# A change to a kernel

A Trainium2 kernel in raw Bass. Each change is traced through the code before it is run; then its result is given, and at the end why.

## The inputs

From the reference program:

~~~python
D_MODEL = 1024
BATCH = 1
SEQ = 1024
DEPTH = 1
D_MIX = D_MODEL
HEAD_DIM = 64
D_HYENA = D_MIX // 2
D_FOURIER = D_MIX - D_HYENA
N_HYENA_HEADS = D_HYENA // HEAD_DIM
N_FOURIER_GROUPS = D_FOURIER // HEAD_DIM
N_MIX_HEADS = N_HYENA_HEADS + N_FOURIER_GROUPS
D_IN_PROJ = 3 * D_HYENA + D_FOURIER
SHORT_CONV = 3
FILTER_EMB = 33
FILTER_BANDS = (FILTER_EMB - 1) // 2
FILTER_ORDER = 64
N_INNER_MLPS = 2
DECAY_FAST_PCT = 0.3
DECAY_SLOW_PCT = 1.5
DECAY_TARGET = 1e-2
N_GROUPS = 4
EXPERTS_PER_GROUP = 8
N_EXPERTS = N_GROUPS * EXPERTS_PER_GROUP
TOP_K = 2
D_EXPERT = D_MODEL // 2
MOE_BLOCK = 128
EPS = 1e-6
CHUNK = 64
BAND_CHUNKS = 9
ATTN_HEADS = 8
ATTN_WIDTH = ATTN_HEADS * HEAD_DIM
POOL_WINDOWS = (2, 4, 8, 16)
POOL_GROUPS = len(POOL_WINDOWS)
POOL_WIDTH = D_MODEL // 2
POOL_GROUP_DIM = POOL_WIDTH // POOL_GROUPS
MAX_REL_DIST = 256
N_REL = 2 * MAX_REL_DIST + 1
D_FF = 2816
CONV_WIDTH = 3
N_BRANCH = 2
_drawn_inputs = setup_inputs
def setup_inputs(seed=0):
    out = dict(first_inputs(seed))
    for name, value in second_inputs(seed + 1).items():
        if name != "x":
            out[name + "_2"] = value
    return out
def setup_inputs(seed=0):
    import zlib
    import numpy as np
    out = dict(_drawn_inputs(seed))
    spreads = {}
    factors = {'f_b_in': 3.695,
     'f_freq': 3.945,
     'b_group': 5.377,
     'b_router': 4.203,
     'b_gate_2': 8.0,
     'rel_bias_2': 6.346,
     'conv_b_2': 6.838}
    for name, (base, spread) in spreads.items():
        noise = np.random.default_rng([zlib.crc32(name.encode()), seed]).standard_normal(out[name].shape)
        drawn = base * np.exp(spread * noise) if base else spread * noise
        out[name] = jnp.asarray(drawn.astype(out[name].dtype))
    for name, factor in factors.items():
        out[name] = (out[name] * factor).astype(out[name].dtype)
    return out
~~~

## The kernel

This version passes the check below. Parts that the changes do not touch are left out, as marked.

~~~python
from contextlib import ExitStack, contextmanager
import numpy as np
import concourse.bass as bass
from concourse import mybir
ALU = mybir.AluOpType
ACT = mybir.ActivationFunctionType
AX_X = mybir.AxisListType.X
F32 = mybir.dt.float32
I32 = mybir.dt.int32
F32R = mybir.dt.float32r
P = 128
SEQ = 1024
D = 1024
TT = SEQ // P
KT = D // P
BANK = 512
EPS = 1e-6
D_HYENA = 512
# ... lines 19 to 24 stand in the diff
HALF = SEQ // 2
JT = HALF // P
TWO_PI = 2.0 * np.pi
QUART = HALF // 2
# ... lines 29 to 61 left out
KEYS = BAND + CHUNK
KEY_TILES = KEYS // P
REL = 256
EXT = P + KEYS - 1
WINDOWS = (2, 4, 8, 16)
D_FF = 2816
FT = D_FF // P
# ... lines 69 to 82 left out
def col(params, name, i, rows=P):
    at, n = COLS[name]
# ... lines 85 to 88 left out
        self.sem = sem
# ... lines 90 to 103 left out
class SplitRing:
# ... lines 105 to 116 left out
    def load(self, engine, s, use, source, first=False):
# ... lines 118 to 120 left out
    def high(self, act, s, use, first=False):
# ... lines 122 to 124 left out
        self.nc.scalar.activation(self.high_part[:, s], self.place(s, use), ACT.Copy).then_inc(self.high_done[s], 1)
# ... lines 126 to 133 left out
class WideProduct:
    def __init__(self, nc, m, mem, name, xT, weight, raw, raw_in, ps):
        def sb(part, shape):
            return mem.enter_context(nc.sbuf_tensor(f"{name}_{part}", shape, F32R))
        self.nc, self.xT, self.weight, self.raw, self.ps = nc, xT, weight, raw, ps
# ... lines 139 to 149 left out
    def weight_high(self, act, k):
        act.wait_ge(self.raw_in[k], 16)
        self.nc.scalar.activation(self.w[0][:, k, :], self.raw[k], ACT.Copy).then_inc(self.w_high, 1)
# ... lines 153 to 181 left out
def quarter_rows(A, n, a):
    rows = A["half_tables"][n, a * 2 * P:(a + 1) * 2 * P, 0:QUART]
# ... lines 184 to 212 left out
def project_first(nc, m, A, hT, filt):
    with ExitStack() as mem:
        sem = m.sem
# ... lines 216 to 222 left out
        ps = mem.enter_context(nc.psum_tensor("proj_ps", [P, PAIRS, 2, BANK], F32))
# ... lines 224 to 232 left out
        squares = filt.lag_sum[:, 0:2, :].rearrange("p h c -> p (h c)")
        sums, rms, rstd = (mem.enter_context(nc.sbuf_tensor(f"norm1_{part}", [P, TT], F32)) for part in ("sums", "rms", "rstd"))
# ... lines 235 to 238 left out
        rstd_done = sem("norm1_rstd_done")
# ... lines 240 to 248 left out
        def _(sp):
# ... lines 250 to 271 left out
            for par in range(2):
                for phase in range(2):
                    at = 4 * par + 2 * phase
                    rows = A["decay"][par * HALF:(par + 1) * HALF, :].rearrange("(a p s) c -> p s a c", p=P, s=2)
                    sp.dma_start(filt.decay[:, at:at + 2, :], rows[:, phase, :, :]).then_inc(filt.decay_in, 16)
# ... lines 277 to 283 left out
        def _(pe):
# ... lines 285 to 312 left out
            def taps(n):
# ... lines 314 to 318 left out
                rows = slice(n % 2 * F_ORDER, (n % 2 + 1) * F_ORDER)
# ... lines 320 to 351 left out
        def _(act):
            def leave(t):
                act.wait_ge(full_done, t + 1)
                nc.scalar.activation(hT[0][:, :, t * P:(t + 1) * P], full[:, t % 2, :, :], ACT.Copy).then_inc(high_done, 1)
            act.wait_ge(m.eps_set, 1)
            for t in range(TT):
# ... lines 358 to 360 left out
                nc.scalar.activation(squares, x[:, t, :], ACT.Square, accum_out=sums[:, t:t + 1]).then_inc(summed, 1)
# ... lines 362 to 392 left out
        def _(pool):
# ... lines 394 to 399 left out
            for t in range(TT):
                pool.wait_ge(high_done, t + 1)
                here = slice(t * P, (t + 1) * P)
# ... lines 403 to 411 left out
        def _(dve):
# ... lines 413 to 450 left out
            nc.vector.memset(m.eps[:], EPS).then_inc(m.eps_set, 1)
            dve.wait_ge(params_in, 16)
            for t in range(TT):
                dve.wait_ge(rms_done, t + 1)
                nc.vector.reciprocal(rstd[:, t:t + 1], rms[:, t:t + 1]).then_inc(rstd_done, 1)
                dve.wait_ge(rstd_done, t + 1)
                if t >= 2:
                    dve.wait_ge(turned, t - 1)
                nc.vector.tensor_scalar(scaled[:, t % 2, :], x[:, t, :], rstd[:, t:t + 1], None, ALU.mult).then_inc(scaled_done, 1)
# ... lines 460 to 465 left out
            for c in range(COUNT):
# ... lines 467 to 470 left out
                if c >= 3 * HT:
# ... lines 472 to 475 left out
                    if c == SIZE_AFTER + 1:
                        dve.wait_ge(filt.size_mm, 1)
                        at, n = COLS["f_bias"]
                        nc.vector.reciprocal(m.inv_size[:], filter_ps[:, 0, 0:HT])
# ... lines 480 to 499 left out
def transform_mixes(nc, m, A, filt):
    with ExitStack() as mem:
        def sb(name, shape, dt=F32):
            return mem.enter_context(nc.sbuf_tensor(name, shape, dt))
        sem = m.sem
        SLOTS = 4
        pair = sb("pair", [P, 2 * P])
        znat = sb("znat", [P, 2 * JT, D_HYENA])
        U = sb("U", [P, 2, 2, JT, BANK])
        folded = sb("folded", [P, 2, HT, 2, QUART])
# ... lines 510 to 516 stand in the diff
        even_part = flat[:, 0:4 * SEQ].rearrange("p (g f c) -> p g f c", g=2, c=BANK)
        odd_part = folded[:].rearrange("p a h q n -> p a (h q n)").rearrange("p g (f c) -> p g f c", c=BANK)
        V = flat.rearrange("p (g r f c) -> p g r f c", g=2, r=4, c=BANK)
# ... lines 520 to 526 stand in the diff
        lag_sum, lag_dif, spec_table = filt.lag_sum, filt.lag_dif, filt.table
        lag_neg = chan[:, 0, :, :, :].rearrange("p a h n -> p a (h n)").rearrange("p a (b n) -> p a b n", b=2)
        spec_even = chan[:, 1, :, :, :].rearrange("p a h n -> p a (h n)").rearrange("p a (b n) -> p (a b) n", b=2)
        spec_later = znat[:, 0:2, :]
# ... lines 531 to 547 left out
        mid_kept = sem("mid_kept")
# ... lines 549 to 554 stand in the diff
        mixed = sem("mix_mixed")
# ... lines 556 to 558 left out
        rstd_done = sem("head_rstd_done")
        rstd_high_done = sem("head_rstd_high_done")
        rstd_split = sem("head_rstd_split")
        spread_mm = sem("head_spread_mm")
        normed = sem("head_normed0")
# ... lines 564 to 567 left out
        SQUARED = tuple(range(HT, KT)) + tuple(range(HT))
        block = mem.enter_context(nc.Block())
        def table_tile(n):
# ... lines 571 to 577 left out
            return A["back_tables"][par, trig, f * P:(f + 1) * P, h * QUART:(h + 1) * QUART]
        def place(n):
            here = table[:, n % SLOTS, :]
            if n >= BACK:
                return here[:, 0:QUART]
            return here.rearrange("p (s f) -> p s f", s=2) if n < DFT else here
# ... lines 584 to 588 left out
        def _(sp):
            for n in range(N_TILES):
                if n >= SLOTS:
                    sp.wait_ge(tab_used, n - SLOTS + 1)
                sp.dma_start(place(n), table_tile(n)).then_inc(tab_in[n % SLOTS], 16)
# ... lines 594 to 603 stand in the diff
        @block.tensor
        def _(pe):
# ... lines 606 to 700 left out
            for f in range(2):
                pe.wait_ge(v_done, f + 1)
                for h in range(2):
                    for par in range(2):
                        for trig in range(2):
                            n = BACK + f * 8 + h * 4 + par * 2 + trig
                            arrived(n)
                            for phase in range(2):
                                at = (2 * phase + par) * P
                                for c in range(HT):
                                    last = nc.tensor.matmul(ps[:, HT * h + c, at:at + P],
                                                            V[:, trig, par + 2 * phase, f, c * P:(c + 1) * P],
                                                            table[:, n % SLOTS, phase:QUART:2],
                                                            start=(f == 0 and par == 0 and trig == 0 and phase == 0),
                                                            stop=(f == 1 and par == 1 and trig == 1 and phase == 1))
                            last.then_inc(tab_used, 1)
# ... lines 717 to 739 stand in the diff
        def _(act):
            def keep_chan(n):
                act.wait_ge(chan_mm, n + 1)
                par, a = n // 2, n % 2
                nc.scalar.activation(chan[:, par, a, :, :].rearrange("p (b c) n -> p b (c n)", b=2),
                                     ps[:, 2 * a:2 * a + 2, :], ACT.Copy).then_inc(chan_kept, 1)
            for n in range(2 * JT):
                act.wait_ge(z_turned, n + 1)
                nc.scalar.activation(znat[:, n, :], ps[:, n % 4, :], ACT.Copy).then_inc(z_kept, 1)
            for g in range(4):
# ... lines 750 to 753 left out
                nc.scalar.activation(later[:, g % 2], ps[:, at:at + 2, :], ACT.Copy).then_inc(later_kept, 1)
            act.wait_ge(filt.lags_done, 2 * JT)
            for trig, data in enumerate((lag_sum, lag_dif)):
                nc.scalar.activation(lag_neg[:, trig, :, :], data[:, 2 * JT - 2:2 * JT, :], ACT.Copy, scale=-1.0) \
                    .then_inc(neg_done, 1)
            for trig in range(2):
# ... lines 760 to 762 left out
                nc.scalar.activation(spec_later, ps[:, 2:4, :], ACT.Copy).then_inc(spec_later_kept, 1)
# ... lines 764 to 769 left out
            for i in range(2):
                nc.scalar.activation(mids[:, i, :], ps[:, 4, 0:HT], ACT.Copy, scale=float((1 - 2 * i) / np.sqrt(SEQ * HEAD))).then_inc(mid_kept, 1)
            act.wait_ge(mid_kept, 2)
            act.wait_ge(tab_used, DFT + 4)
            for c in range(HT):
                for i in range(2):
                    nc.scalar.activation(four_low[:, c, i:HALF:2], ps[:, 4 + c, i:HALF:2], ACT.Identity,
                                         bias=mids[:, i, c:c + 1]).then_inc(four_kept, 1)
            act.wait_ge(tab_used, DFT + 8)
            nc.scalar.activation(four_high, ps[:, 0:4, :], ACT.Copy).then_inc(four_kept, 1)
            def square(h, c):
# ... lines 781 to 812 stand in the diff
            for trig, op in enumerate((ALU.add, ALU.subtract)):
                last = nc.gpsimd.tensor_tensor(folded[:, trig, :, 0, 1:QUART], given[:, :, 2:HALF:2],
# ... lines 815 to 821 left out
        def _(dve):
# ... lines 823 to 825 left out
            for g in range(4):
                par, trig = g // 2, g % 2
                dve.wait_ge(later_kept, g + 1)
                here, other = ps[:, 4 * (g % 2):4 * (g % 2) + 2, :], later[:, g % 2]
                into = odd_part if par else even_part
                nc.vector.tensor_tensor(into[:, trig, 0:2, :], here, other, ALU.add)
                if par:
                    nc.vector.tensor_tensor(into[:, 1 - trig, 2:4, :], here, other, ALU.subtract).then_inc(split_done, 1)
                else:
                    first, second = (other, here) if trig else (here, other)
# ... lines 836 to 883 left out
            for h in range(2):
                dve.wait_ge(tab_used, BACK + 8 + 4 * (h + 1))
                for c in range(HT):
                    x0 = by_residue(c, h)
# ... lines 888 to 907 stand in the diff
            return mem.enter_context(nc.sbuf_tensor(name, shape, dt))
        sem = m.sem
# ... lines 910 to 916 stand in the diff
        x_rest = sb("mix_rest", [P, 2, KT, P], F32R)
        sums = sb("norm2_sums", [P, TT])
# ... lines 919 to 923 left out
        squares = raw[:, 4, :]
        g_row = raw[:, 5, :]
        ps_w = mem.enter_context(nc.psum_tensor("w_out_ps", [P, 2, 2, BANK], F32))
        ps_t = mem.enter_context(nc.psum_tensor("norm2_ps", [P, 2, BANK], F32))
        ps_l = mem.enter_context(nc.psum_tensor("logit_ps", [P, BANK], F32))
        ps_m = mem.enter_context(nc.psum_tensor("head_mean_ps", [P, BANK], F32))
# ... lines 930 to 933 left out
        spread_banks = (ps_t[:, 0, :], ps_t[:, 1, :], ps_m[:], ps_l[:])
        g_in = sem("norm2_gamma_in")
        rstd_done = sem("head_rstd_done2")
        rstd_high_done = sem("head_rstd_high_done2")
        rstd_split = sem("head_rstd_split2")
        spread_mm = sem("head_spread_mm2")
        normed = sem("head_normed")
# ... lines 941 to 987 left out
                                    g_col[:].unsqueeze(2).to_broadcast([P, KT, NL]), ALU.mult).then_inc(router_scaled, 1)
# ... lines 989 to 1004 stand in the diff
                if t >= 2:
                    pe.wait_ge(added, t - 1)
                for k in range(KT):
                    if t == 0:
                        pe.wait_ge(w_rest_done, k + 1)
# ... lines 1010 to 1019 stand in the diff
                        turn(t - 1)
                    for half in range(2):
                        cols = slice(half * BANK, (half + 1) * BANK)
# ... lines 1023 to 1025 left out
            def turn(t):
                pe.wait_ge(added, t + 1)
# ... lines 1028 to 1041 stand in the diff
                H = P // 2
# ... lines 1043 to 1046 left out
            def logits(t):
# ... lines 1048 to 1054 stand in the diff
                    .then_inc(router.logit_mm, 1)
            tile_product(0)
            across(0, 0)
# ... lines 1058 to 1068 left out
        def _(act):
            def weight_high(k):
                act.wait_ge(m.w_out_in[k], 16)
# ... lines 1072 to 1078 stand in the diff
                act.wait_ge(added, t + 1)
# ... lines 1080 to 1083 left out
                nc.scalar.activation(squares, m.res[:, t, :], ACT.Square, accum_out=sums[:, t:t + 1]).then_inc(tile_squared, 1)
                act.wait_ge(tile_squared, t + 1)
                nc.scalar.activation(rms[:, t:t + 1], sums[:, t:t + 1], ACT.Sqrt, bias=m.eps[:], scale=1.0 / D) \
                    .then_inc(tile_rms, 1)
            def keep(t):
# ... lines 1089 to 1091 left out
                nc.scalar.activation(hT[:, t % 2, :, :].rearrange("p (b k) c -> p b (k c)", b=2), ps_t[:], ACT.Copy) \
                    .then_inc(hT_done, 1)
            def keep_logits(t):
# ... lines 1095 to 1097 left out
                nc.scalar.activation(logitT[:], ps_m[:, 0:P], ACT.Copy).then_inc(logitT_kept, 1)
            weight_high(0)
            tile_high(0)
            for k in range(1, KT):
# ... lines 1102 to 1108 stand in the diff
                norm(t)
# ... lines 1110 to 1115 left out
        def _(dve):
            def weight_rest(k):
                dve.wait_ge(w_high_done, k + 1)
# ... lines 1119 to 1130 stand in the diff
                nc.vector.tensor_tensor(x_rest[:, t % 2, :, :], m.mixT[:, :, t * P:(t + 1) * P],
# ... lines 1132 to 1137 left out
            def reciprocal_root(t):
                dve.wait_ge(tile_rms, t + 1)
                nc.vector.reciprocal(norm_rstd[:, t:t + 1], rms[:, t:t + 1]).then_inc(tile_rstd, 1)
# ... lines 1141 to 1153 left out
            weight_rest(0)
# ... lines 1155 to 1167 stand in the diff
                dve.wait_ge(router.logit_mm, t + 1)
# ... lines 1169 to 1176 left out
            for t in range(TT):
                if t == 2:
                    dve.wait_ge(router.loaded, 112)
                    for slot in range(2):
                        nc.vector.tensor_scalar(router.place[:, slot, :], router.tokens[:], -float(NOWHERE), None, ALU.add)
# ... lines 1182 to 1192 left out
def first_mixer(nc, m, A):
    m.w_out_in = [m.sem(f"w_out_in{k}") for k in range(KT)]
    at = nc.sbuf_base + -nc.sbuf_base % 32 + ExpertWeights.FIRST[0] * UNIT * 4
    m.early_raw = nc.alloc_sbuf_tensor_at("expert_early_raw", [P, len(ExpertWeights.FIRST), UNIT], F32, offset=at)
# ... lines 1197 to 1206 stand in the diff
                    filt = Filter(nc, m, mem)
# ... lines 1208 to 1210 left out
class Router:
    def __init__(self, nc, m, mem):
        def sb(name, shape, dt=F32):
            return mem.enter_context(nc.sbuf_tensor(name, shape, dt))
        self.b = sb("router_b", [P, NL])
        self.before = sb("before", [P, P])
# ... lines 1217 to 1221 left out
        self.tokens = sb("token_ids", [P, TT])
# ... lines 1223 to 1227 left out
    def load(self, sp, A):
# ... lines 1229 to 1235 left out
        sp.dma_start(self.tokens[:], A["token_ids"]).then_inc(self.loaded, 16)
# ... lines 1237 to 1289 left out
class Rows:
    SLOTS = 3
    def __init__(self, nc, m, mem):
        self.nc, self.m = nc, m
        self.data = mem.enter_context(nc.sbuf_tensor("rows", [CAP, self.SLOTS, D], F32))
# ... lines 1295 to 1299 left out
def route(nc, m, A, router, weights, rows):
    with ExitStack() as mem:
        def sb(name, shape, dt=F32):
            return mem.enter_context(nc.sbuf_tensor(name, shape, dt))
        sem = m.sem
        before, idx, limits, ps = router.before, router.idx, router.limits, router.ps
# ... lines 1306 to 1319 left out
        both = sb("both", [P, TT, EXPERTS])
        paired = sb("paired", [P, EXPERTS, TT + 1])
        going_on = sb("going_on", [P, EXPERTS, TT + 1])
        earlier = sb("earlier", [P, EXPERTS, TT + 1])
# ... lines 1324 to 1339 left out
        placed_w = nc.alloc_sbuf_tensor_at("placed_weights", [P, 2, TT, listed_blocks], F32,
                                           offset=nc.sbuf_base + -nc.sbuf_base % 32)
# ... lines 1342 to 1363 left out
        def _(sp):
# ... lines 1365 to 1369 left out
            sp.wait_ge(rows.landed[0], 16)
# ... lines 1371 to 1393 left out
        def _(pool):
# ... lines 1395 to 1397 left out
            nc.gpsimd.memset(rows.data[:], 0.0).then_inc(rows.blank, 1)
            pool.wait_ge(rows.blank, 1)
# ... lines 1400 to 1517 left out
def experts(nc, m, A, weights, taken):
    with ExitStack() as mem:
        def sb(name, shape, dt=F32):
            return mem.enter_context(nc.sbuf_tensor(name, shape, dt))
        sem = m.sem
# ... lines 1523 to 1525 left out
        rows, rows_in = taken.data, taken.landed
# ... lines 1527 to 1582 left out
        def x_high_part(act):
            nc.scalar.activation(x_high[:], ps_x[:, :, 0:CAP], ACT.Copy).then_inc(x_high_done, 1)
# ... lines 1585 to 1587 left out
        def hid_high_part(act):
            nc.scalar.activation(hid_high[:], ps_hid[:, :, 0:CAP], ACT.Copy).then_inc(hid_high_done, 1)
# ... lines 1590 to 1592 left out
        def left(act, s, w):
            nc.scalar.activation(y[:, s, 0:BANK], ps_y[0:CAP, 0, :], ACT.Copy, scale=w).then_inc(y_left, 1)
# ... lines 1595 to 1862 left out
def mixture(nc, m, A):
    with ExitStack() as mem:
        with ExitStack() as places:
            weights = ExpertWeights(nc, m, places, A)
            weights.add_parts(nc, places)
            rows = Rows(nc, m, places)
# ... lines 1869 to 1874 left out
    at = QKVU_COLS[kind] + c * P
    return A["w_in_2"][0].rearrange("(k p) n -> p k n", p=P)[:, :, at:at + P]
def project_second(nc, m, A, hT):
    with ExitStack() as mem:
        sem = m.sem
# ... lines 1880 to 1887 left out
        squares, gamma_row = m.attT[:, 0, :], m.gamma_row[:]
        final_row, final_in = m.final_row[:], m.final_in
        stats = mem.enter_context(nc.sbuf_tensor("norm3_stats", [P, 7, TT], F32))
        totals, rms, rstd = ([stats[:, 2 * i + n, :] for n in range(2)] for i in range(3))
        squared = [sem(f"{name}_squared") for name in ("final", "norm3")]
        rms_done = [sem(f"{name}_rms_done") for name in ("final", "norm3")]
        rstd_done = [sem(f"{name}_rstd_done") for name in ("final", "norm3")]
        normed = sem("final_normed")
# ... lines 1896 to 1905 left out
        sums = place[:, 5 * D:5 * D + 2 * LONG].rearrange("p (n c) -> p n c", n=2)
        m.bias = place[:, 2 * D:2 * D + HEADS * KEYS].rearrange("p (h k) -> p h k", h=HEADS)
# ... lines 1908 to 1911 left out
        ps = mem.enter_context(nc.psum_tensor("qkvu_ps", [P, 4, 2, BANK], F32))
# ... lines 1913 to 1922 left out
        tiles = [job for job in jobs if job[0] != "g"]
# ... lines 1924 to 1928 left out
        def bank(j, half):
# ... lines 1930 to 1938 left out
        def _(sp):
            for t in range(2, TT):
                m.combined_rows.load(sp, t)
            for t in range(TT):
                sp.wait_ge(normed, t + 1)
# ... lines 1944 to 1960 left out
            for h in range(HEADS):
                rows = bass.AP(tensor=m.bias_rows.tensor, offset=h * P * EXT + P - 1, ap=[[EXT - 1, P], [1, KEYS]])
                sp.dma_start(m.bias[:, h, :], rows).then_inc(bias_in, 16)
        @block.tensor
        def _(pe):
# ... lines 1966 to 2014 left out
            for kk in range(KT // 2):
                n = len(tiles) + kk
                ring.arrived(pe, n % S, n // S)
                for t in range(TT):
                    here = slice(t * P, (t + 1) * P)
# ... lines 2020 to 2165 left out
def band_attention(nc, m, A):
    with ExitStack() as mem:
        def sb(name, shape, dt=F32):
            return mem.enter_context(nc.sbuf_tensor(name, shape, dt))
        sem = m.sem
# ... lines 2171 to 2210 left out
        def _(pe):
            def scores(n):
# ... lines 2213 to 2217 left out
                for at in range(0, width, BANK):
                    n_keys = min(BANK, width - at)
                    for h in range(2):
                        rows = slice(HEAD * h, HEAD * (h + 1))
# ... lines 2222 to 2259 left out
        def _(act):
            def exponent(n, h):
                width = key_tiles(ITEMS[n][0]) * P
                act.wait_ge(ntop_done, 2 * n + h + 1)
                nc.scalar.activation(score[:, n % R, h, 0:width], score[:, n % R, h, 0:width], ACT.Exp,
                                     bias=ntop[:, n, h:h + 1], accum_out=total[:, n, h:h + 1]).then_inc(exp_done, 1)
# ... lines 2266 to 2319 left out
        def sb(name, shape, dt=F32):
            return mem.enter_context(nc.sbuf_tensor(name, shape, dt))
        sem = m.sem
# ... lines 2323 to 2466 left out
        def sb(part, shape):
            return mem.enter_context(nc.sbuf_tensor(f"{name}_{part}", shape, F32))
        self.res = res
        self.squares = sb("squares", [P, D])
        self.sums = sb("sums", [P, TT])
        self.rms = sb("rms", [P, TT])
        self.rstd = sb("rstd", [P, TT])
# ... lines 2474 to 2479 left out
        self.rstd_done = m.sem(f"{name}_rstd_done")
# ... lines 2481 to 2490 left out
    def vector_part(self, nc, dve, m, t, ps, res_in=None):
# ... lines 2492 to 2507 left out
def mix_output(nc, m, A, raw, blocks, up):
    with ExitStack() as mem:
        sem = m.sem
        norm = PostNorm(nc, m, mem, "mix_post", m.res)
        ps = mem.enter_context(nc.psum_tensor("w_o_ps", [P, 2, 2, BANK], F32))
        ps_t = mem.enter_context(nc.psum_tensor("norm4_ps", [P, 2, KT, P], F32))
        wide = WideProduct(nc, m, mem, "w_o", m.mixT, A["w_o_2"][0], raw, m.w_o_in, ps)
        sums, rms, rstd = (mem.enter_context(nc.sbuf_tensor(f"norm4_{part}", [P, TT], F32)) for part in ("sums", "rms", "rstd"))
# ... lines 2516 to 2518 left out
        rstd_done = sem("norm4_rstd_done")
# ... lines 2520 to 2577 left out
        def _(dve):
            H = KT // 2
            at, _ = COLS["norm_ffn_pre_2"]
            gamma = m.params[:, at:at + KT].unsqueeze(2).to_broadcast([P, KT, P])
            def normed(t):
# ... lines 2583 to 2621 left out
class TokenBlocks:
    ORDER = B11, B21, T2, T1, T3, T4, B22 = range(7)
    def __init__(self, nc, m, mem):
        self.nc, self.m = nc, m
        H = KT // 2
# ... lines 2627 to 2634 left out
    def place(self, given, plain, mixed):
        H = KT // 2
        if given in (self.T1, self.T2, self.T3):
            return mixed[:, (self.T1, self.T2, self.T3).index(given)]
        k, tokens = {self.B11: (0, 0), self.B21: (H, 0), self.T4: (0, BANK), self.B22: (H, BANK)}[given]
# ... lines 2640 to 2663 left out
def ffn_up(nc, m, A, blocks, up, pieces):
    with ExitStack() as mem:
        def sb(name, shape, dt=F32):
            return mem.enter_context(nc.sbuf_tensor(name, shape, dt))
        sem = m.sem
        H = KT // 2
        SLOTS = 10
# ... lines 2671 to 2674 left out
        sums = flat[:, 4 * D:6 * D].rearrange("p (n k c) -> p n k c", n=4, k=H)
# ... lines 2676 to 2684 left out
        ps = mem.enter_context(nc.psum_tensor("up_ps", [P, 8, BANK], F32))
# ... lines 2686 to 2875 left out
class DownPieces:
    SLOTS = 3
# ... lines 2878 to 2889 left out
        sem = m.sem
# ... lines 2891 to 2899 left out
        ps = mem.enter_context(nc.psum_tensor("down_ps", [P, QUAD, 2, BANK], F32))
# ... lines 2901 to 3016 left out
def second_block(nc, m, A, section):
    m.res_dram = nc.dram_tensor("residual", (SEQ, D), F32).ap()
    m.prod_dram = nc.dram_tensor("gated_products", (FT, P, SEQ), F32).ap()
    m.bias_rows = nc.dram_tensor("bias_rows", (HEADS, P, EXT), F32).ap()
    with ExitStack() as mem:
        mem.enter_context(nc.sbuf_tensor("mixT2_room", [P, KT, SEQ], F32))
        m.mixT = m.mixT2
        with ExitStack() as mem2:
            def sb(name, shape, dt=F32):
                return mem2.enter_context(nc.sbuf_tensor(name, shape, dt))
# ... lines 3027 to 3033 left out
            with nc.sbuf_tensor("v", [P, TT, ATT], F32) as m.v:
                m.ring_high_at = nc.sbuf_base + -nc.sbuf_base % 32
                with nc.sbuf_tensor("qkvu_w_room", [P, 4, KT, P], F32):
# ... lines 3037 to 3077 left out
        def sb(name, shape, dt=F32):
            return ctx.enter_context(nc.sbuf_tensor(name, shape, dt))
        self.sem = nc.alloc_semaphore
# ... lines 3081 to 3085 left out
        self.eps = sb("eps", [P, 1])
# ... lines 3087 to 3102 left out
        def sem(name):
            made.append(nc.alloc_semaphore(name))
            return made[-1]
        self.sem = sem
        yield
        self.sem = whole
# ... lines 3109 to 3137 left out
    before = np.triu(np.ones((P, P)), 1)
# ... lines 3139 to 3173 left out
    arrays, A = {}, {}
    for name, a in _laid_out(inputs).items():
        arrays[f"in_{name}_dram"] = a
        A[name] = nc.dram_tensor(f"in_{name}_dram", a.shape, mybir.dt.from_np(a.dtype), kind="ExternalInput").ap()
# ... lines 3178 to 3181 left out
~~~

## The check

Each version is built for the chip and then run in the instruction-level simulator with its race detector on. The run must end, and the outputs must be finite and agree with the reference within bounds. A version can fail by a data race, a semaphore race, a deadlock, NaN or inf, wrong values, a read of memory that it has not written, or a refusal by the build. The simulator fills memory that was never written with NaN and refuses most reads of bytes that still belong to an earlier tile.

## Change 1, to the kernel above

~~~diff
--- before.py
+++ after.py
@@ -19,6 +19,7 @@
 HT = D_HYENA // P
 HEAD = 64
 NH = D // HEAD
+STRIP = 32
 F_EMB = 33
 F_BANDS = (F_EMB - 1) // 2
 F_ORDER = 64
@@ -510,7 +511,7 @@
         chan = sb("chan", [P, 2, 2, HT, 2 * P])
         table = sb("mix_table", [P, SLOTS, HALF])
         mids = sb("mids", [P, 2, HT])
-        pick = sb("head_pick", [P, KT, NH])
+        pick = sb("head_pick", [P, KT + 1, NH])
         root_table = sb("root_table", [P, 1])
         ps = mem.enter_context(nc.psum_tensor("mix_ps", [P, 8, BANK], F32))
         flat = m.res[:].rearrange("p t d -> p (t d)")
@@ -520,7 +521,7 @@
         w_out_raw = m.K[:].rearrange("p a b f c -> p (a b f c)").rearrange("p (n c) -> p n c", c=SEQ)
         later = chan[:, 1, :, :, :].rearrange("p a h n -> p a (h n)").rearrange("p a (b n) -> p a b n", b=2)
         squares = [U[:, h].rearrange("p a f c -> p (a f) c") for h in range(2)]
-        head_rows = znat[0:NH, 0:2, :].rearrange("p a n -> p (a n)").rearrange("p (k n) -> p k n", n=P)
+        head_rows = znat[:, 0:2, :].rearrange("p a n -> p (a n)").rearrange("p (k n) -> p k n", n=P)
         spread_r, rstd, rstd_high, rstd_rest = m.head_spread_r, m.head_rstd, m.head_rstd_high, m.head_rstd_rest
         four_low = folded[:, 0, :, :, :].rearrange("p h q n -> p h (q n)")
         four_high = folded[:, 1, :, :, :].rearrange("p h q n -> p h (q n)")
@@ -549,6 +550,7 @@
         v_done = sem("v_done")
         four_kept = sem("four_kept")
         pick_in = sem("head_pick_in")
+        pick_blank = sem("head_pick_blank")
         head_rows_in = sem("head_spread_in")
         spread_done = sem("head_spread_done")
         given_done = sem("mix_given_done")
@@ -594,10 +596,11 @@
                 if n >= BACK + 12:
                     if n == BACK + 12:
                         sp.wait_ge(v_done, 2)
-                        sp.dma_start(head_rows, A["head_spread"]).then_inc(head_rows_in, 16)
+                        for g in range(4):
+                            sp.dma_start(head_rows[g * STRIP:g * STRIP + NH], A["head_spread"]).then_inc(head_rows_in, 16)
                     load_w_out(sp, n - (BACK + 12))
                 if n == 1:
-                    sp.dma_start(pick[:], A["head_pick"]).then_inc(pick_in, 16)
+                    sp.dma_start(pick[:, 0:KT, :], A["head_pick"]).then_inc(pick_in, 16)
                     sp.dma_start(pair[:], A["pair_table"].rearrange("p t c -> p (t c)")).then_inc(pair_in, 16)
             for k in range(N_TILES - (BACK + 12), KT):
                 load_w_out(sp, k)
@@ -717,23 +720,27 @@
             def mean(h, ns):
                 for n in ns:
                     pe.wait_ge(squared[h], n + 1)
-                    last = nc.tensor.matmul(ps[0:NH, h, :], pick[:, SQUARED[n], :], squares[h][:, SQUARED[n], :],
-                                            start=(n == 0), stop=(n == KT - 1))
+                    c = SQUARED[n]
+                    for g in range(2 * h, 2 * h + 2):
+                        tokens = slice(g % 2 * QUART, (g % 2 + 1) * QUART)
+                        last = nc.tensor.matmul(ps[g * STRIP:(g + 1) * STRIP, h, 0:QUART], pick[:, c:c + 2, :],
+                                                squares[h][:, c, tokens], start=(n == 0), stop=(n == KT - 1))
                     if n == KT - 1:
                         last.then_inc(mean_mm[h], 1)
             pe.wait_ge(pick_in, 16)
+            pe.wait_ge(pick_blank, 1)
             pe.wait_ge(mixed, HT)
             mean(0, range(KT))
+            mean(1, range(HT))
             pe.wait_ge(mixed, 2 * HT)
-            mean(1, range(HT))
             pe.wait_ge(spread_done, 1)
             pe.wait_ge(rstd_split, 1)
             for c in range(KT):
                 if c >= 6:
                     pe.wait_ge(normed, c - 5)
                 bank = ps[:, 2 + c % 6, 0:QUART]
-                nc.tensor.matmul(bank, spread_r[:, c, :], rstd_high[:, 0:QUART], start=True, stop=False)
-                nc.tensor.matmul(bank, spread_r[:, c, :], rstd_rest[:, 0:QUART], start=False, stop=True) \
+                nc.tensor.matmul(bank, spread_r[0:NH, c, :], rstd_high[0:NH, :], start=True, stop=False)
+                nc.tensor.matmul(bank, spread_r[0:NH, c, :], rstd_rest[0:NH, :], start=False, stop=True) \
                     .then_inc(spread_mm, 1)
             mean(1, range(HT, KT))
         @block.scalar
@@ -781,32 +788,33 @@
                 here = slice(h * BANK, (h + 1) * BANK)
                 nc.scalar.activation(squares[h][:, c, :], m.mixT[:, c, here], ACT.Square).then_inc(squared[h], 1)
             def head_rms(h):
+                here = slice(2 * h * STRIP, 2 * (h + 1) * STRIP)
                 act.wait_ge(mean_mm[h], 1)
-                nc.scalar.activation(rstd[:, h * BANK:(h + 1) * BANK], ps[0:NH, h, :], ACT.Sqrt, bias=m.eps[0:NH, :]) \
+                nc.scalar.activation(rstd[here, :], ps[here, h, 0:QUART], ACT.Sqrt, bias=m.eps[here, :]) \
                     .then_inc(rms_done, 1)
-            def head_rstd_high(i):
-                here = slice(i * QUART, (i + 1) * QUART)
-                act.wait_ge(rstd_done, i + 1)
-                nc.scalar.activation(rstd_high[:, here], rstd[:, here], ACT.Copy).then_inc(rstd_high_done, 1)
+            def head_rstd_high():
+                here = slice(0, 2 * STRIP)
+                act.wait_ge(rstd_done, 1)
+                nc.scalar.activation(rstd_high[here, :], rstd[here, :], ACT.Copy).then_inc(rstd_high_done, 1)
             nc.scalar.activation(root_table[:], m.eps[:], ACT.Sqrt)
             act.wait_ge(v_done, 2)
             for h in range(2):
                 act.wait_ge(given_done, h + 1)
                 for c in range(HT, KT):
                     square(h, c)
-            act.wait_ge(head_rows_in, 16)
+            act.wait_ge(head_rows_in, 4 * 16)
             nc.scalar.activation(spread_r[:], head_rows, ACT.Copy).then_inc(spread_done, 1)
             for h in range(2):
                 for c in range(HT):
                     act.wait_ge(mixed, h * HT + c + 1)
                     square(h, c)
             head_rms(0)
-            head_rstd_high(0)
-            head_rstd_high(1)
+            head_rstd_high()
             head_rms(1)
         @block.gpsimd
         def _(pool):
             given = m.mixT[:, HT:2 * HT, :]
+            nc.gpsimd.memset(pick[:, KT:KT + 1, :], 0.0).then_inc(pick_blank, 1)
             pool.wait_ge(U_done, 1)
             nc.gpsimd.tensor_copy(folded[:, 0, :, 0, 0:1], given[:, :, 0:1])
             nc.gpsimd.memset(folded[:, 1, :, 0, 0:1], 0.0)
@@ -888,20 +896,17 @@
                     nc.vector.scalar_tensor_tensor(
                         out=x0, in0=ps[:, HT * h + c, :].rearrange("p (r i) -> p r i", r=4),
                         scalar=m.inv_size[:, c:c + 1], in1=x0, op0=ALU.mult, op1=ALU.mult).then_inc(mixed, 1)
-            def head_rstd(i):
-                here = slice(i * QUART, (i + 1) * QUART)
-                nc.vector.reciprocal(rstd[:, here], rstd[:, here]).then_inc(rstd_done, 1)
-                dve.wait_ge(rstd_high_done, i + 1)
-                nc.vector.tensor_tensor(rstd_rest[:, here], rstd[:, here], rstd_high[:, here].bitcast(F32),
-                                        ALU.subtract).then_inc(rstd_split, 1)
+            here = slice(0, 2 * STRIP)
             dve.wait_ge(rms_done, 1)
-            head_rstd(0)
+            nc.vector.reciprocal(rstd[here, :], rstd[here, :]).then_inc(rstd_done, 1)
+            dve.wait_ge(rstd_high_done, 1)
+            nc.vector.tensor_tensor(rstd_rest[here, :], rstd[here, :], rstd_high[here, :].bitcast(F32),
+                                    ALU.subtract).then_inc(rstd_split, 1)
             for c in range(KT):
                 dve.wait_ge(spread_mm, c + 1)
                 nc.vector.scalar_tensor_tensor(out=m.mixT[:, c, 0:QUART], in0=m.mixT[:, c, 0:QUART],
                                                scalar=col(m.params, "mix_g", c), in1=ps[:, 2 + c % 6, 0:QUART],
                                                op0=ALU.mult, op1=ALU.mult).then_inc(normed, 1)
-            head_rstd(1)
 def head_norm_route(nc, m, A):
     with ExitStack() as mem:
         def sb(name, shape, dt=F32):
@@ -910,7 +915,7 @@
         router = m.router
         sb("head_area", [P, 4 * SEQ])
         spread_r, rstd, rstd_high, rstd_rest = m.head_spread_r, m.head_rstd, m.head_rstd_high, m.head_rstd_rest
-        LATER = (slice(QUART, BANK), slice(BANK, SEQ))
+        LATER = 3
         w_high = sb("w_out_high", [P, KT, D], F32R)
         w_rest = sb("w_out_rest", [P, KT, D], F32R)
         x_high = sb("mix_high", [P, 2, KT, P], F32R)
@@ -989,16 +994,16 @@
         @block.tensor
         def _(pe):
             def across(i, first):
-                here = LATER[i]
+                rows = slice((i + 1) * STRIP, (i + 1) * STRIP + NH)
                 if i:
                     pe.wait_ge(rstd_split, 1)
                 for c in range(first, first + 4):
                     n = i * KT + c
                     if n >= 4:
                         pe.wait_ge(normed, n - 3)
-                    bank = spread_banks[c % 4][:, 0:here.stop - here.start]
-                    nc.tensor.matmul(bank, spread_r[:, c, :], rstd_high[:, here], start=True, stop=False)
-                    nc.tensor.matmul(bank, spread_r[:, c, :], rstd_rest[:, here], start=False, stop=True) \
+                    bank = spread_banks[c % 4][:, 0:QUART]
+                    nc.tensor.matmul(bank, spread_r[rows, c, :], rstd_high[rows, :], start=True, stop=False)
+                    nc.tensor.matmul(bank, spread_r[rows, c, :], rstd_rest[rows, :], start=False, stop=True) \
                         .then_inc(spread_mm, 1)
             def tile_product(t, between=None):
                 pe.wait_ge(x_rest_done, t + 1)
@@ -1010,10 +1015,10 @@
                     elif t == 1:
                         if k == 1:
                             across(0, 4)
-                        if k == 3:
-                            across(1, 0)
-                        if k == 5:
-                            across(1, 4)
+                        if k in (2, 4):
+                            across(1, 2 * k - 4)
+                        if k in (5, 7):
+                            across(2, 2 * k - 10)
                     elif k == KT // 2:
                         if t == 2:
                             logits_across(0)
@@ -1028,14 +1033,14 @@
                 if t:
                     pe.wait_ge(hT_done, t)
                 else:
-                    pe.wait_ge(normed, 2 * KT)
+                    pe.wait_ge(normed, LATER * KT)
                 for k in range(KT):
                     last = nc.tensor.transpose(ps_t[:, k // 4, k % 4 * P:(k % 4 + 1) * P], m.res[:, t, k:D:KT], m.ident[:])
                 last.then_inc(turned, 1)
             def logits_across(t):
                 pe.wait_ge(hT_done, t + 1)
                 if t == 0:
-                    pe.wait_ge(normed, 2 * KT)
+                    pe.wait_ge(normed, LATER * KT)
                     pe.wait_ge(router_scaled, 1)
                 else:
                     pe.wait_ge(logitT_kept, t)
@@ -1048,7 +1053,7 @@
                 pe.wait_ge(logitT_kept, t + 1)
                 if t == 0:
                     pe.wait_ge(pick_done, 1)
-                    pe.wait_ge(normed, 2 * KT)
+                    pe.wait_ge(normed, LATER * KT)
                 else:
                     pe.wait_ge(logit_out, t)
                 nc.tensor.matmul(ps_l[:, t * NL:(t + 1) * NL], logitT[:], router_pick[:], start=True, stop=True) \
@@ -1072,7 +1077,7 @@
                 nc.scalar.activation(w_high[:, k, :], raw[:, k, :], ACT.Copy).then_inc(w_high_done, 1)
             def tile_high(t):
                 if t >= 2:
-                    act.wait_ge(normed, KT if t < TT // 2 else 2 * KT)
+                    act.wait_ge(normed, t // 2 * KT)
                     act.wait_ge(tile_done, t - 1)
                 nc.scalar.activation(x_high[:, t % 2, :, :], m.mixT[:, :, t * P:(t + 1) * P], ACT.Copy).then_inc(x_high_done, 1)
             def norm(t):
@@ -1102,7 +1107,7 @@
                 weight_high(k)
             tile_high(1)
             act.wait_ge(rstd_done, 1)
-            nc.scalar.activation(rstd_high[:, BANK:SEQ], rstd[:, BANK:SEQ], ACT.Copy).then_inc(rstd_high_done, 1)
+            nc.scalar.activation(rstd_high[2 * STRIP:P, :], rstd[2 * STRIP:P, :], ACT.Copy).then_inc(rstd_high_done, 1)
             for t in range(TT):
                 if t + 2 < TT:
                     tile_high(t + 2)
@@ -1119,12 +1124,12 @@
                 nc.vector.tensor_tensor(w_rest[:, k, :], raw[:, k, :], w_high[:, k, :].bitcast(F32), ALU.subtract) \
                     .then_inc(w_rest_done, 1)
             def head_normed(i):
-                here = LATER[i]
+                here = slice((i + 1) * QUART, (i + 2) * QUART)
                 for c in range(KT):
                     dve.wait_ge(spread_mm, i * KT + c + 1)
                     nc.vector.scalar_tensor_tensor(out=m.mixT[:, c, here], in0=m.mixT[:, c, here],
                                                    scalar=col(m.params, "mix_g", c),
-                                                   in1=spread_banks[c % 4][:, 0:here.stop - here.start],
+                                                   in1=spread_banks[c % 4][:, 0:QUART],
                                                    op0=ALU.mult, op1=ALU.mult).then_inc(normed, 1)
             def tile_rest(t):
                 dve.wait_ge(x_high_done, t + 1)
@@ -1155,13 +1160,13 @@
             tile_rest(0)
             for k in range(1, KT):
                 weight_rest(k)
-            nc.vector.reciprocal(rstd[:, BANK:SEQ], rstd[:, BANK:SEQ]).then_inc(rstd_done, 1)
+            nc.vector.reciprocal(rstd[2 * STRIP:P, :], rstd[2 * STRIP:P, :]).then_inc(rstd_done, 1)
             tile_rest(1)
             dve.wait_ge(rstd_high_done, 1)
-            nc.vector.tensor_tensor(rstd_rest[:, BANK:SEQ], rstd[:, BANK:SEQ], rstd_high[:, BANK:SEQ].bitcast(F32),
+            nc.vector.tensor_tensor(rstd_rest[2 * STRIP:P, :], rstd[2 * STRIP:P, :], rstd_high[2 * STRIP:P, :].bitcast(F32),
                                     ALU.subtract).then_inc(rstd_split, 1)
-            head_normed(0)
-            head_normed(1)
+            for i in range(LATER):
+                head_normed(i)
             dve.wait_ge(m.x_in, 16 * TT)
             dve.wait_ge(g_in, 16)
             def take_logits(t):
@@ -1197,10 +1202,10 @@
     with nc.sbuf_tensor("K", [P, 2, 2, JT, BANK], F32) as m.K:
         with nc.sbuf_tensor("mixT", [P, KT, SEQ], F32) as m.mixT:
             at = nc.sbuf_base + -nc.sbuf_base % 32
-            m.head_spread_r = nc.alloc_sbuf_tensor_at("head_spread_r", [NH, KT, P], F32R, offset=at)
-            m.head_rstd = nc.alloc_sbuf_tensor_at("head_rstd", [NH, SEQ], F32, offset=at + SEQ * 4)
-            m.head_rstd_high = nc.alloc_sbuf_tensor_at("head_rstd_high", [NH, SEQ], F32R, offset=at + 2 * SEQ * 4)
-            m.head_rstd_rest = nc.alloc_sbuf_tensor_at("head_rstd_rest", [NH, SEQ], F32R, offset=at + 3 * SEQ * 4)
+            m.head_spread_r = nc.alloc_sbuf_tensor_at("head_spread_r", [P, KT, P], F32R, offset=at)
+            m.head_rstd = nc.alloc_sbuf_tensor_at("head_rstd", [P, QUART], F32, offset=at + SEQ * 4)
+            m.head_rstd_high = nc.alloc_sbuf_tensor_at("head_rstd_high", [P, QUART], F32R, offset=at + 2 * SEQ * 4)
+            m.head_rstd_rest = nc.alloc_sbuf_tensor_at("head_rstd_rest", [P, QUART], F32R, offset=at + 3 * SEQ * 4)
             with nc.sbuf_tensor("zT", [P, HT, SEQ], F32) as m.zT:
                 with nc.sbuf_tensor("hT1_high", [P, KT, SEQ], F32R) as high, \
                         nc.sbuf_tensor("hT1_rest", [P, KT, SEQ], F32R) as rest, ExitStack() as mem:
~~~

### Trace

1. The hunks in order.
- `STRIP = 32` is a new constant.
- `pick` grows to `[P, KT + 1, NH]`, 64 bytes more per partition.
- `head_rows` now views all 128 partitions of `znat[:, 0:2, :]`.
- Semaphore `pick_blank` is new.
- SP: four DMAs into `head_rows` strips, and the pick DMA goes to `pick[:, 0:KT, :]`.
- PE: `mean` writes 32-row strips, `mean(1, range(HT))` moves above the wait on `mixed`, and spread operands are sliced to `0:NH`.
- ACT: `head_rms` works on partition halves, there is one `head_rstd_high`, and the wait becomes `4 * 16`.
- Pool: a memset of `pick[:, KT]`.
- DVE: one reciprocal and one subtraction on partitions 0 to 63.
- Next block: `LATER = 3`, `across` on strips 1 to 3, new call points, `normed` thresholds, and high/rest work on `2 * STRIP:P`.
- The four placed tensors get 128 partitions, and `head_rstd`, `head_rstd_high` and `head_rstd_rest` shorter rows.

2. `pick[:, c:c + 2, :]`: is slot c + 1 written, and what lands in the extra rows? With SQUARED = (4,5,6,7,0,1,2,3), c = 4 reads slots 4,5; c = 7 reads slots 7,8; c = 3 reads slots 3,4. Slots 0 to 7 come from the DMA (`pick_in` 16). Slot 8 comes from `nc.gpsimd.memset(pick[:, KT:KT + 1, :], 0.0).then_inc(pick_blank, 1)`. PE waits on both before `mean`. The two writers touch disjoint bytes, and the memset is first on its queue. The stationary operand has 2 × 16 = 32 columns. Output rows 0 to 15 of a strip are the old means. Rows 16 to 31 are sums of squares under a neighbour's pick: finite and, for an averaging pick, not negative. They exist so that ACT can read 64 consecutive written partitions.

3. Strips in PSUM. g = 0,1 write bank 0, partitions 0–31 and 32–63. g = 2,3 write bank 1, partitions 64–95 and 96–127. Does `start=True` of one group clear another? The Trainium skill's PSUM page makes the zero region the bank times the quadrants written, so groups in different quadrants of one bank stay independent. The starts 0/32/64/96 are the column tile positions that the TensorE page names. Each output has 256 fp32 columns, within a bank. `last` belongs to the second g; PE matmuls complete in program order, so one increment covers both.

4. The moved `mean(1, range(HT))` runs after `mixed` ≥ 4 only. Is bank 1 still being read? The DVE loop for h = 0 reads banks `HT * h + c` = 0..3 and gives `mixed` 1..4. For h = 1 it reads banks 4..7. Bank 1 is free at 4. The needed `squared[1]` values 1..4 come from ACT's first loop over `given_done`, before the low squares, so no cycle forms. Spread matmuls use banks 2 to 7 and stay below `pe.wait_ge(mixed, 2 * HT)`. ACT's `head_rms(0)` reads bank 0 while PE writes bank 1 and up: no bank conflict.

5. `head_rows` on 128 partitions. The DMAs write partitions 0–15, 32–47, 64–79 and 96–111, four increments of 16. ACT waits for 64, the full sum, so no intermediate value is trusted. The Copy into `spread_r[:]` also reads partitions 16–31 and the like, which no DMA fills. Is that unwritten memory? `znat[:, n, :]` is filled for all partitions by the `z_kept` copies, and `spec_later` is the same slice, written again later. The bytes belong to the same tensor and are finite. ACT's wait on `v_done` 2 comes after the spectrum work that used them. Those rows of `spread_r` are never read: matmuls take `0:NH` or `rows` of 16. The DMA follows `sp.wait_ge(v_done, 2)`, as needed against earlier readers of these columns.

6. Placed tensors over `zT`. `spread_r` is 8 × 128 × 4 = 4096 bytes at `at`; the others take 1024 bytes at +4096, +8192 and +12288. All fit the 16 KiB of `zT`, and `head_area` reserves that range later. Wider partitions now overwrite all of `zT`'s rows there. ACT's writes come after `z_turned` for every n and after `v_done` 2. Any further reader of `zT` in left-out lines is not visible; a reader of all 128 partitions would equally have met the old write on 0–15.

7. Values in the first block. `head_rms(0)`: `rstd[0:64]` from `ps[0:64, 0, 0:256]`, all written, bias `m.eps[0:64]`. DVE waits `rms_done` 1, then the reciprocal, `rstd_done` 1; ACT's high part, `rstd_high_done` 1; DVE's subtraction, `rstd_split` 1; PE waits 1. Each read follows its writer through a semaphore. Both SBUF inputs of the subtraction start at partition 0. `head_rms(1)` reads `ps[64:128, 1, 0:256]` into `rstd[64:128]`, after `mean_mm[1]`. Strip rows 16–31 are at worst 1/sqrt(EPS) = 1000, so no infinity arises.

8. Second block. DVE takes the reciprocal on `rstd[64:128]`, ACT waits `rstd_done` 1 and makes the high half, and DVE waits `rstd_high_done` 1 and makes the rest. Inputs and outputs all start at partition 64. `across(0)` uses rows 32–47, finished in the first block. `across(1)` uses 64–79 and `across(2)` 96–111, guarded by `rstd_split` 1. Stationary and moving operands start on the same strip, and 96 is a listed row tile position. Token quarter i + 1 matches strip g = i + 1, since strip g holds tokens g·256 to g·256 + 255.

9. Calls and counts. After `tile_product(0)`: n = 0..3. At t = 1: k = 1 gives n = 4..7; k = 2 gives `across(1, 0)`; k = 4 gives `across(1, 4)`; k = 5 gives `across(2, 0)`; k = 7 gives `across(2, 4)`. That is 24 products. The bank for n was last used by n − 4, and the wait is `normed` ≥ n − 3: n = 4 needs 1, n = 8 needs 5, n = 23 needs 20. DVE's `head_normed` needs `spread_mm` n + 1 only, so each side trails the other by a reachable count. Successive row tiles into one bank are separated by DVE's read, so the row-tile collision of the PSUM page is not met. `ps_w` is a separate allocation.

10. Thresholds in `tile_high`: t = 2,3 need 8, t = 4,5 need 16, t = 6,7 need 24, which match quarters 1, 2, 3. Tiles 0 and 1 lie in quarter 0, normalised earlier. `turn(0)`, `logits_across(0)` and `logits(0)` wait for 24 before reusing `ps_t`, `ps_m` and `ps_l`. The call of `turn(0)` is in left-out lines; a call before k = 7 of tile 1 would deadlock, and nothing printed puts it there. The logits at t = 2 come after all 24 products are issued.

11. Are any other users of the old layout left? The old `head_rstd(1)` and `head_rstd_high(1)` went together with their second counts: no printed wait asks for 2 on `rstd_done`, `rstd_high_done` or `rstd_split`. `LATER[i]` no longer appears.

12. Weighing. No certain fault was found. The riskiest new access is ACT's read of partly unloaded `head_rows`, closed by `nc.scalar.activation(znat[:, n, :], ...)`, which fills every partition; next is the 32-column stationary operand with two free dimensions and the tile positions at 96, on which the builder's own checks are unseen. The forecast is a pass, with a small remaining chance of a build refusal.

Verdict before the run: it passes the check (chance of passing: 84 in 100).

### Result

The version passed the check. It also gave the right result on a Trainium2 chip.

## Why change 1 passed

A near version failed with a data race:

~~~text
PsumBankConflict: PSUM bank conflict (core 0): PE WRITE(norm2_ps) and the earlier PE WRITE(norm2_ps) both use PSUM bank 4, partitions 0-31, and nothing orders them: the earlier instruction is PE instruction #1302 and engine PE is only synchronized with PE instructions through #1282. PSUM collision: two Tensor Engine matmuls from different row tiles (stationary operands at SBUF partitions 64 and 96, tiling mode 32x128) write the same PSUM bank quadrant (partitions 0-127 and 0-127) without ordering. The PE array runs different row tiles of one tiling mode concurrently; on trn2 this is NRT error 1004 (PSUM_COLLISION) at 4 or more fp32 columns per matmul and silently wrong sums at 1-2 columns.
[cut]
~~~

From that version to this one (the hunks that bear on the fault; 8 others are left out):

~~~diff
--- before.py
+++ after.py
@@ -995,5 +995,5 @@
         def _(pe):
             def across(i, first):
-                here = LATER[i]
+                rows = slice((i + 1) * STRIP, (i + 1) * STRIP + NH)
                 if i:
                     pe.wait_ge(rstd_split, 1)
@@ -1002,11 +1002,8 @@
                     if n >= 4:
                         pe.wait_ge(normed, n - 3)
-                    for g in range(here.start // QUART, here.stop // QUART):
-                        rows = slice(g * STRIP, g * STRIP + NH)
-                        at = g * QUART - here.start
-                        bank = spread_banks[c % 4][:, at:at + QUART]
-                        nc.tensor.matmul(bank, spread_r[rows, c, :], rstd_high[rows, :], start=True, stop=False)
-                        last = nc.tensor.matmul(bank, spread_r[rows, c, :], rstd_rest[rows, :], start=False, stop=True)
-                    last.then_inc(spread_mm, 1)
+                    bank = spread_banks[c % 4][:, 0:QUART]
+                    nc.tensor.matmul(bank, spread_r[rows, c, :], rstd_high[rows, :], start=True, stop=False)
+                    nc.tensor.matmul(bank, spread_r[rows, c, :], rstd_rest[rows, :], start=False, stop=True) \
+                        .then_inc(spread_mm, 1)
             def tile_product(t, between=None):
                 pe.wait_ge(x_rest_done, t + 1)
~~~

The riskiest place is `across`, where the spread product for each token quarter now takes its operands from its own strip, so products from row tiles at partitions 32, 64 and 96 write the same `spread_banks`. The TensorE and PSUM pages give the rule: different row tiles of one tiling mode run concurrently and must not write one bank × quadrant without synchronisation.

In the near version one step of the loop issued the products for g = 2 and g = 3 back to back into `spread_banks[c % 4][:, at:at + QUART]`: strips at 64 and 96, the two halves of one bank, nothing between. The message names those two start partitions and bank 4 of `norm2_ps`; disjoint columns do not help.

Here each `across(i, first)` call uses one strip and one quarter, `[:, 0:QUART]`. The four banks c % 4 turn, and product n first meets `pe.wait_ge(normed, n - 3)`. `normed` n - 3 is DVE's increment for product n - 4, the bank's last user, and DVE issued it only after `spread_mm` n - 3, which that product's last matmul gave. So when the strip changes, at n = 8 and n = 16, PE waits for `normed` 5 and 13, and the earlier row tile has left the bank. The high and rest matmuls of one n share a row tile.

The trace in hindsight. The forecast was right. Step 9 decided it: the recounted waits (n = 4 needs 1, n = 8 needs 5, n = 23 needs 20) hold, and DVE's read separates successive row tiles in a bank. The pass settles for the simulator the doubts of step 12 on the 32-column stationary operand and the position at 96, and the left-out call of `turn(0)` in step 10; the chip run also gave the right result. Steps 6 and 10 rested partly on left-out lines, and both said so; step 2's "averaging pick" is a guess about `A["head_pick"]`, whose values are not printed.

To carry over. When K = 16 matmuls move to strips at different start partitions, list for each PSUM bank × quadrant the row tiles of one tiling mode that write it in turn, and find between each two a wait that covers the earlier one (here the wait on a reader's semaphore) or an explicit drain; disjoint columns of the bank do not separate them.
